# A change to a kernel

A Trainium2 kernel in raw Bass. Each change is traced through the code before it is run; then its result is given, and at the end why.

## The inputs

From the reference program:

~~~python
D_MODEL = 2048
BATCH = 1
SEQ = 256
DEPTH = 1
CTX_LEN = 256
GRID_W = 64
HEAD_DIM = 128
ATT_W = (3 * D_MODEL) // 4
N_Q_HEADS = ATT_W // HEAD_DIM
N_KV_HEADS = 4
Q_PER_KV = N_Q_HEADS // N_KV_HEADS
KV_W = N_KV_HEADS * HEAD_DIM
FNET_W = D_MODEL // 4
N_FNET_GROUPS = 4
FNET_GROUP = FNET_W // N_FNET_GROUPS
ROPE_THETA = 10000.0
ROPE_AXIS_DIM = HEAD_DIM // 2
ROPE_NFREQ = ROPE_AXIS_DIM // 2
Q_BLOCK = 128
EPS = 1e-6
OFF_Q = 0
OFF_K = OFF_Q + ATT_W
OFF_V = OFF_K + KV_W
OFF_ZA = OFF_V + KV_W
OFF_UB = OFF_ZA + ATT_W
OFF_ZB = OFF_UB + FNET_W
OFF_GA = OFF_ZB + FNET_W
OFF_GB = OFF_GA + D_MODEL
IN_W = OFF_GB + D_MODEL
R_ZA = 0
R_UB = OFF_UB - OFF_ZA
R_ZB = OFF_ZB - OFF_ZA
R_GA = OFF_GA - OFF_ZA
R_GB = OFF_GB - OFF_ZA
SB_HEADS = 16
SB_HEAD_DIM = 128
SB_BLOCK = 128
GDN_HEADS = 16
GDN_K_DIM = 128
GDN_V_DIM = 128
GDN_CONV = 4
GDN_CHUNK = 64
D_FF = -(-8 * D_MODEL // (3 * 256)) * 256
D_SB = SB_HEADS * SB_HEAD_DIM
D_GDN_K = GDN_HEADS * GDN_K_DIM
def setup_inputs(seed=0):
    out = dict(first_inputs(seed))
    for name, value in second_inputs(seed + 1).items():
        if name != "x":
            out[name + "_2"] = value
    return out
def setup_inputs(seed=0):
    import zlib
    import numpy as np
    out = dict(_drawn_inputs(seed))
    spreads = {}
    factors = {'ctx': 3.473,
     'b_ada': 8.0,
     'norm_g': 8.0,
     'q_norm_g': 8.0,
     'k_norm_g': 8.0,
     'final_g': 5.395,
     'b_mod_2': 2.756,
     'norm1_w_2': 8.0,
     'q_norm_w_2': 26.307,
     'k_norm_w_2': 28.749,
     'o_norm_w_2': 8.0,
     'norm2_w_2': 8.0}
    for name, (base, spread) in spreads.items():
        noise = np.random.default_rng([zlib.crc32(name.encode()), seed]).standard_normal(out[name].shape)
        drawn = base * np.exp(spread * noise) if base else spread * noise
        out[name] = __import__('jax').numpy.asarray(drawn.astype(out[name].dtype))
    for name, factor in factors.items():
        out[name] = (out[name] * factor).astype(out[name].dtype)
    return out
~~~

## The kernel

This version passes the check below. Parts that the changes do not touch are left out, as marked.

~~~python
import itertools
from collections import deque
from contextlib import ExitStack
import numpy as np
import concourse.bass as bass
from concourse import mybir
ACT = mybir.ActivationFunctionType
ALU = mybir.AluOpType
AX = mybir.AxisListType
F32 = mybir.dt.float32
F32R = mybir.dt.float32r
BF16 = mybir.dt.bfloat16
I32 = mybir.dt.int32
EPS = 1e-6
# ... lines 15 to 22 stand in the diff
MARGIN = 1.2
# ... lines 24 to 30 stand in the diff
N_K1 = 2048
K_TRI, K_TRII, K_MASK, K_M1, K_MNEG, K_SBM = 256, 384, 512, 1280, 1536, 1792
N_K2 = 1920
class Count:
    def __init__(self, handle):
        self.handle, self.value = handle, 0
    def add(self, n, when):
        self.value += n
        return [(self, self.value, when)]
def expected(tokens):
    return max((t[2] for t in tokens), default=0.0)
class Queue:
    def __init__(self, done, tail):
        self.ops, self.done, self.seen, self.time, self.tail = [], done, {}, 0.0, tail
    def wait(self, tokens):
        self.time = max(self.time, expected(tokens))
        for count, value, _ in tokens:
            if self.seen.get(count, 0) < value:
                self.seen[count] = value
                self.ops.append((count, value))
    def put(self, fn, needs, tell=True, cost=0.1):
        self.wait(needs)
        self.time += cost
        if not tell:
            self.ops.append(fn)
            return None
        count = self.done
        self.ops.append(lambda e: fn(e).then_inc(count.handle, 1))
        return count.add(1, self.time + self.tail)
    def mark(self):
        return [(self.done, self.done.value, self.time)]
# ... lines 62 to 67 left out
class Store:
    def __init__(self, items, reserve=0):
        self.free = deque((x, []) for x in items)
        self.reserve = reserve
        self.leaving, self.left = [], []
    def take(self):
        while len(self.free) <= self.reserve:
            yield None
        return self.free.popleft()
    def give(self, item, tokens):
        to = self.left if any(item is x for x in self.leaving) else self.free
        to.append((item, tokens))
    def retire(self, items):
        self.leaving = items
        old, self.free = self.free, deque()
        for x in old:
            self.give(*x)
def block_kernel(nc, src, out):
    es = ExitStack()
    sem = lambda name: Count(es.enter_context(nc.semaphore(name)))
    base = 16512
    place = lambda name, shape, dtype, at: nc.alloc_sbuf_tensor_at(name, shape, dtype, offset=base + at)
    at = 0
    RAW = [place(f"raw{i}", [128, 1024], F32, at + 4096 * i) for i in range(NR)]
    at += 4096 * NR
    HI = [place(f"whi{i}", [128, 1024], F32R, at + 4096 * i) for i in range(NH)]
    at += 4096 * NH
    LO = [place(f"wlo{i}", [128, 1024], F32R, at + 4096 * i) for i in range(NL)]
    at += 4096 * NL
    a_h = at
    HL = place("act", [128, 2, 2, 16, 256], F32R, at)
    H, L = HL[:, 0, :, :, :], HL[:, 1, :, :, :]
    at += 65536
    a_c = at
    XC = place("xc", [128, 16, 512], F32, a_c)
    KT = place("k_t", [128, 4, 512], F32, a_c)
    V = place("v_tok", [128, 4, 512], F32, a_c + 8192)
    PB = [place(f"prob{i}", [128, 2, 512], F32, a_c + 16384 + 4096 * i) for i in range(2)]
    PTB = [place(f"prob_t{i}", [128, 4, 256], F32, a_c + 24576 + 4096 * i) for i in range(2)]
    MHL = place("m_act", [128, 2, 16, 256], F32R, a_c)
    MH, ML = MHL[:, 0, :, :], MHL[:, 1, :, :]
    XS = place("xs", [128, 16, 256], F32, a_h + 16384)
    TX2 = [place(f"tx2_{i}", [128, 512], F32, a_c + 2048 * i) for i in range(4)]
    TX = [place(f"tx{i}", [128, 256], F32, a_c + 8192 + 1024 * i) for i in range(8)]
    MA = place("merge_a", [128, 16, 256], F32, a_c)
    OB = place("out_b", [128, 16, 256], F32, a_c + 16384)
    HR = place("h_res", [128, 16, 256], F32, a_c + 16384)
    FHL = place("ff_act", [128, 2, 6, 256], F32R, a_c)
# ... lines 116 to 121 stand in the diff
    K2 = place("k2", [128, N_K2 - 256], F32, a_k + 1024)
    KB = place("kb", [128, 256], BF16, a_k + 1024 + 4 * (N_K2 - 256))
    at += 8192
    COLS = place("cols", [128, N_COLS], F32, at)
    at += 4 * N_COLS
# ... lines 127 to 133 stand in the diff
    BETA = place("beta", [128, 2, 16], F32, at)
    G = place("g", [128, 2, 16], F32, at + 128)
    GB = place("g_bias", [128, 3, 16], F32, at + 256)
    EA = place("ea", [128, 16], F32, at + 448)
    DTB = place("dtb", [128, 16], F32, at + 512)
    at += 576
    SM = [place(f"small{i}", [128, 8], F32, at + 32 * i) for i in range(32)]
    at += 1024
    T2 = [place(f"t2_{i}", [128, 512], F32, at + 2048 * i) for i in range(6)]
    T2R = [place(f"t2r_{i}", [128, 512], F32R, at + 2048 * i) for i in range(6)]
    T2R += [place(f"tx2r_{i}", [128, 512], F32R, a_c + 2048 * i) for i in range(4)]
    def rounded(tile):
        return next(r for t, r in zip(T2 + TX2, T2R) if t is tile)
    at += 2048 * 6
    n1 = (229344 - base - at) // 1024
    T1 = [place(f"t1_{i}", [128, 256], F32, at + 1024 * i) for i in range(n1)]
# ... lines 150 to 152 left out
    PE, AC, DV, GP, SP = (Queue(sem(n), tail) for n, tail in
                          (("pe", 0.22), ("act", 0.12), ("dve", 0.12), ("pool", 0.02), ("sp", 0.1)))
    raw_in = [sem(f"raw_in{i}") for i in range(NR)]
    banks = Store(PS)
    t1 = Store(T1)
    t2 = Store(T2)
# ... lines 159 to 164 left out
    col = lambda i, n=1: COLS[:, i:i + n]
    eps = col(C_EPS)
    def k2(i, n=128):
        return K2[:, i - 256:i - 256 + n]
    def size(x):
        n = 1
        for d in x.shape[1:]:
            n *= d
        return n
    psum = lambda x: isinstance(x.tensor, bass.PSumTensorHandle)
    column = lambda x: x is not None and not isinstance(x, float)
    table = ["tanh"]
    def ln_table():
        if table[0] != "ln":
            table[0] = "ln"
            AC.put(lambda e: e.preload_act_table_set("natural_log_exp_and_others"), [], tell=False, cost=1.28)
    def act(o, i, func, needs, scale=1.0, bias=None, accum=None):
        kw = {"scale": scale}
        load = 0.0
        if func == ACT.Ln:
            ln_table()
        elif func == ACT.Tanh and table[0] != "tanh":
            table[0], load = "tanh", 1.29
        if bias is not None:
            kw["bias"] = bias
        if accum is not None:
            kw["accum_out"] = accum
        cost = load + (0.05 if psum(i) else 0.11) + size(o) / 1210 + 0.09 * (column(scale) + column(bias) + (accum is not None))
        return AC.put(lambda e: e.activation(o, i, func, **kw), needs, cost=cost)
    def copy(o, i, needs, scale=1.0):
        return act(o, i, ACT.Copy, needs, scale=scale)
    def copy_v(o, i, needs):
        return DV.put(lambda e: e.tensor_copy(o, i), needs, cost=0.07 + size(o) * (0.00104 if psum(i) else 0.00052))
    def tt(o, a, b, op, needs, q=None):
        return (q or DV).put(lambda e: e.tensor_tensor(o, a, b, op), needs, cost=max(0.4, size(o) * 0.0036) if q else 0.07 + size(o) * 0.00104)
    def ts(o, a, s1, op0, needs, s2=None, op1=None, q=None):
        cost = 0.4 if q else (0.07 + 0.06 * column(s1) + size(o) * (0.00104 if psum(a) else 0.00052))
        if op1 is None:
            return (q or DV).put(lambda e: e.tensor_scalar(o, a, s1, None, op0), needs, cost=cost)
        return (q or DV).put(lambda e: e.tensor_scalar(o, a, s1, s2, op0, op1), needs, cost=cost)
    def stt(o, a, s, b, op0, op1, needs, accum=None):
# ... lines 206 to 213 stand in the diff
    def flip_blocks(o, i, needs):
        return DV.put(lambda e: e.transpose(o, i), needs, cost=0.1 + size(o) * 0.00104)
    def dma(o, i, count, needs=(), q=None):
# ... lines 217 to 223 stand in the diff
    def hop(tokens):
        if expected(tokens) > PE.time + 0.05:
            yield [(c, v, when - MARGIN) for c, v, when in tokens]
    def split(kt, s, full, needs, scale=1.0):
        h, l = s[0](kt), s[1](kt)
        yield from hop(needs)
        t = copy(h, full, needs, scale)
        yield from hop(t)
        if scale == 1.0:
            u = lo_part(l, full, h, needs + t)
        else:
            u = stt(l, full, scale, h.bitcast(F32), ALU.mult, ALU.subtract, needs + t)
        return t + u
# ... lines 237 to 243 left out
    def mm_lo(u, w, rhs, last, needs, tell):
        o = u.out if u.width == 512 else u.bank[:, 256:512]
        return mm(o, w, rhs[1], False, last, needs, tell=tell)
    def join(bank, tok):
        x, f = yield from t1.take()
        yield from hop(tok + f)
        c = copy(x[:, :], bank[:, 0:256], tok + f)
# ... lines 251 to 254 left out
    pair = lambda j: (lambda kt: H[:, j, kt, :], lambda kt: L[:, j, kt, :])
    U, W = pair(0), pair(1)
    def rsqrt_cols(y, v, t, needs):
        k = ts(y.bitcast(I32), v.bitcast(I32), -0.5, ALU.mult, needs, float(0x5F3759DF), ALU.add, q=GP)
        for _ in range(3):
            k = tt(t, y, y, ALU.mult, k, q=GP)
            k = tt(t, t, v, ALU.mult, k, q=GP)
            k = ts(t, t, -0.5, ALU.mult, k, 1.5, ALU.add, q=GP)
            k = tt(y, y, t, ALU.mult, k, q=GP)
# ... lines 264 to 268 left out
    def rsqrt_from(y, v, w, k):
        k = act(y, y, ACT.Exp, k, scale=-0.5)
        j = act(w, y, ACT.Square, k)
        yield j
        j = stt(w, v, -0.5, w, ALU.mult, ALU.mult, j)
        return stt(y, w, 1.5, y, ALU.add, ALU.mult, j + k)
    jobs = []
    def step():
        moved = False
        for j in list(jobs):
            if j[1] <= PE.time:
                try:
                    toks = next(j[0])
                    j[1] = expected(toks) + MARGIN if toks else PE.time
                    moved = moved or bool(toks)
                except StopIteration:
                    jobs.remove(j)
                    moved = True
        return moved
    def rest():
        if not step():
            later = [j[1] for j in jobs if j[1] > PE.time]
            if later:
                PE.time = min(later)
    def start(gen, n=0):
        for _ in range(n):
            next(gen)
        jobs.append([gen, 0.0])
# ... lines 297 to 301 left out
    def settle():
        n = 0
        while jobs:
            rest()
            n += 1
            assert n < 9000, "jobs do not end"
    def grab_bank():
        n = 0
        while not banks.free:
            rest()
            n += 1
            assert n < 900, "no bank"
        return banks.free.popleft()
    banks.reserve = 1
    stream = []
    ring = {"hi": 0, "raw": 0}
    class Unit:
        def __init__(self, width, rhs, after, gate=None):
# ... lines 320 to 324 left out
    def add(item):
        stream.append(item)
    def gemm(name, weights, pieces, rhs, after, width=256, kt0=0, gate=None):
# ... lines 328 to 330 left out
        for p in pieces:
            add({"kind": "G", "src": weights(k, p), "cols": 128 * p, "unit": u,
                 "kts": list(range(k, k + p)), "last": n - 1, "kt0": kt0})
            k += p
        return u
    pe_free = {}
    raw_free = {}
    def issue(i):
        it = stream[i]
        if it["kind"] in "GSBM":
            r = ring["raw"]
            ring["raw"] += 1
            it["raw"] = r
            s = r % NR
            needs = raw_free[r - NR] if r >= NR else []
            dst = RAW[s][:, 0:it["cols"]]
            if "shape" in it:
                dst = dst.rearrange("p (a b) -> p a b", a=it["shape"])
            it["in"] = dma(dst, it["src"], raw_in[s], needs)
        elif it["kind"] == "L":
            it["run"]()
# ... lines 352 to 358 stand in the diff
            c = it["cols"]
            raw = RAW[it["raw"] % NR][:, 0:c]
            hi, lo = HI[n % NH][:, 0:c], LO[n % NL][:, 0:c]
            t = copy(hi, raw, it["in"] + (pe_free["hi", n - NH] if n >= NH else []))
            u = lo_part(lo, raw, hi, it["in"] + t + (pe_free["lo", n - NL] if n >= NL else []))
            it["hi"], it["lo"] = t, u
            raw_free[it["raw"]] = t + u
        elif kind == "M":
            kt, half = it["kt"], it["half"]
            raw = RAW[it["raw"] % NR][:, 0:1024]
            a = ACC[:, 1024 * half:1024 * half + 1024]
            w = CA[:, it["vec"], kt:kt + 1]
            key = ("acc", half)
            if kt == 0:
                t = ts(a, raw, w, ALU.mult, it["in"] + state.get(key, []) + state["c_act"])
            else:
                t = stt(a, raw, w, a, ALU.mult, ALU.add, it["in"] + state[key])
            state[key] = t
            raw_free[it["raw"]] = t
        elif kind == "F":
            n = ring["hi"]
            ring["hi"] += 1
            it["n"] = n
            hi, lo = HI[n % NH], LO[n % NL]
            key = ("acc", it["half"])
            a = ACC[:, 1024 * it["half"]:1024 * it["half"] + 1024]
            t = copy(hi[:, :], a, state[key] + pe_free["hi", n - NH])
            u = lo_part(lo[:, :], a, hi[:, :], t + pe_free["lo", n - NL])
            it["hi"], it["lo"] = t, u
            state[key] = t + u
    state = {}
    def piece(it):
        kind = it["kind"]
        if kind == "G":
            run_gemm(it)
        elif kind == "X":
            it["run"]()
        elif kind in "SBF":
            it["pe"](it)
        if kind in "GSBF":
            step()
    def ready(rhs, kt):
        n = 0
        while True:
            x = rhs(kt)
            if x[1] is not None:
                return x
            rest()
            n += 1
            assert n < 2000, "operand is never queued"
    def run_gemm(it):
        u = it["unit"]
        n = it["n"]
        hi, lo = HI[n % NH], LO[n % NL]
        if u.bank is None:
            n_ = 0
            while u.gate and not u.gate():
                rest()
                n_ += 1
                assert n_ < 2000, "gate stays shut"
            u.bank, free = grab_bank()
            PE.wait(free)
        PE.wait(it["hi"])
        count = 0
        for j, kt in enumerate(it["kts"]):
            x, needs = ready(u.rhs, it["kt0"] + kt)
            mm_hi(u, hi[:, 128 * j:128 * j + 128], x, kt == 0, needs)
            count += 2
            if count >= CALLS:
                step()
                count = 0
        last = None
        for j, kt in enumerate(it["kts"]):
            x, needs = u.rhs(it["kt0"] + kt)
            w = lo[:, 128 * j:128 * j + 128]
            end = j == len(it["kts"]) - 1
            last = mm_lo(u, w, x, kt == it["last"], it["lo"], end)
            count += 1
            if count >= CALLS and not end:
                step()
                count = 0
        pe_free[("hi", n)] = pe_free[("lo", n)] = last
        if it["kts"][-1] == it["last"]:
            u.after(u.bank, last)
    def together(units, weights, groups=((0, 4), (4, 4), (8, 4), (12, 4)), parts=None):
        units = [Unit(*u) for u in units]
        out = []
        for k, n in groups:
            counts = parts[n] if parts else [2] * (len(units) // 2)
            out.append([{"kind": "B", "src": weights(i, m, slice(128 * k, 128 * k + 128 * n)), "shape": m, "cols": 128 * m * n,
                         "pe": run_group, "units": units[i:i + m], "kts": range(k, k + n)}
                        for m, i in zip(counts, itertools.accumulate(counts, initial=0))])
        return out
    def run_group(it):
        n = it["n"]
        hi, lo = HI[n % NH], LO[n % NL]
        last = None
        at = 0
        for u in it["units"]:
            if it["kts"][0] == 0:
                u.bank, free = grab_bank()
                PE.wait(free)
            for kt in it["kts"]:
                x, needs = ready(u.rhs, kt)
                w = slice(at, at + 128)
# ... lines 464 to 478 stand in the diff
            if 0 <= i + AHEAD < n:
                prepare(i + AHEAD)
            if i >= 0 and not first:
                piece(stream[i])
        stream.clear()
    l_cols, l_k1, l_k2, l_misc, l_spill = (sem(n) for n in ("l_cols", "l_k1", "l_k2", "l_misc", "l_spill"))
    l_xc = [sem(f"l_xc{i}") for i in range(4)]
    def first_loads():
        state["cols"] = dma(COLS[:, :], src["cols"], l_cols)
    def act_c():
# ... lines 489 to 503 stand in the diff
        state["c_act"] = toks
# ... lines 505 to 553 stand in the diff
        bank, f = yield from banks.take()
        for kt in range(16):
            sq, g = yield from t2.take()
            x = XC[:, kt, :]
            if kt % 2:
                t = tt(sq[:, :], x, x, ALU.mult, state["xc"][kt // 4] + g)
            else:
                t = act(sq[:, :], x, ACT.Square, state["xc"][kt // 4] + g)
            t = mm(bank[:, :], ones, sq[:, :], kt == 0, kt == 15, t + f + state["k1"], tell=True)
            t2.give(sq, t)
        state["squares"] = bank, t
    def norm_in():
        bank, t = state["squares"]
        v, f = yield from t2.take()
        yield t
        t = ts(v[:, :], bank[:, :], 1.0 / 2048, ALU.mult, t + f, EPS, ALU.add)
# ... lines 570 to 573 left out
        t2.give(v, r)
        t2.give(w, r)
        state["r_in"] = y, r
        scale_x(0)
    def tiles_of(j):
        return range(GROUPS[j][0], sum(GROUPS[j]))
    def scale_x(j):
        y, r = state["r_in"]
        for kt in tiles_of(j):
            state["xr", kt] = tt(XC[:, kt, :], XC[:, kt, :], y[:, :], ALU.mult, r)
        if j == len(GROUPS) - 1:
            t2.give(y, state["xr", 15])
    operand = {}
# ... lines 587 to 607 stand in the diff
        else:
            state["xc_read"] = toks
    def halves(x):
        return x, x[:, 0, :], x[:, 1, :]
    def rhs_u(kt):
        return halves(HL[:, :, 0, kt, :]), operand.get(("u", kt))
    def rhs_both(kt):
        return (None, H[:, :, kt, :], L[:, :, kt, :]), operand.get(("u", kt))
    kv_tok = {}
    def swap_halves(o, i, count, needs):
        dma(o[0:64, :], i[64:128, :], count, needs)
        return dma(o[64:128, :], i[0:64, :], count)
    def k_job(kv, bank, tok):
# ... lines 621 to 623 left out
        c = copy(kg[:, :], bank[:, :], f + tok, scale=col(C_KG))
# ... lines 625 to 629 left out
        bank, f = yield from banks.take()
        t = mm(bank[:, :], ones, sq[:, :], True, True, t + f, tell=True)
        v = ts(sq[:, :], bank[:, :], 1.0 / 128, ALU.mult, t, EPS, ALU.add)
# ... lines 633 to 639 left out
        while "xc_read" not in state:
            yield None
        free = state["xc_read"]
# ... lines 643 to 645 left out
        d = tt(KT[:, kv, 256:512], kg[:, 256:512], y[:, 256:512], ALU.mult, r + free)
# ... lines 647 to 652 left out
    def v_job(kv, bank, tok):
        vt, f = yield from t2.take()
        c = copy(vt[:, :], bank[:, :], tok + f)
        banks.give(bank, c)
        yield c
        while "xc_read" not in state:
            yield None
        bank, f = yield from banks.take()
        PE.wait(f)
# ... lines 662 to 664 left out
        o = copy(V[:, :, 128 * kv:128 * kv + 128], bank[:, :].rearrange("p (k d) -> p k d", k=4), t + state["xc_read"])
# ... lines 666 to 668 left out
    def silu_job(key, bank, tok):
# ... lines 670 to 672 left out
        a = act(w[:, :], x[:, :], ACT.Tanh, a + f, scale=0.5)
        yield from hop(a)
        a = stt(x[:, :], w[:, :], 1.0, x[:, :], ALU.add, ALU.mult, a)
        t1.give(w, a)
        gate_tile[key] = x, a
    def q_job(h, bank, tok):
# ... lines 679 to 683 left out
        c = copy(qg[:, 0:256], qg[:, 0:256], s, scale=col(C_QG))
# ... lines 685 to 688 left out
        bank, f = yield from banks.take()
        PE.wait(f + s)
# ... lines 691 to 694 left out
        k = ts(v, bank[:, 0:2], 1.0 / 128, ALU.mult, t + f, EPS, ALU.add)
# ... lines 696 to 698 left out
        r = ts(y, y, QS, ALU.mult, r, q=GP)
# ... lines 700 to 706 left out
        while ("k", kv) not in kv_tok:
# ... lines 708 to 710 left out
        for i in range(2):
# ... lines 712 to 714 left out
            m = DV.put(lambda e, o=mx[:, i:i + 1], x=bank: e.tensor_reduce(o, x[:, :], axis=AX.X, op=ALU.max), t + r, cost=0.62)
            m = stt(mx[:, i:i + 1], mx[:, i:i + 1], -1.0, y[:, i:i + 1], ALU.mult, ALU.mult, m)
            yield from hop(m)
            e = act(p[:, i, :], bank[:, :], ACT.Exp, m + fp, scale=y[:, i:i + 1], bias=mx[:, i:i + 1], accum=su[:, i:i + 1])
# ... lines 719 to 721 left out
        k = DV.put(lambda e, o=v, x=su: e.reciprocal(o, x), e)
        n = []
        for i in range(2):
            n += ts(p[:, i, :], p[:, i, :], v[:, i:i + 1], ALU.mult, k, 0.5, ALU.mult)
# ... lines 726 to 729 left out
        for x in range(2):
            bank, f = yield from banks.take()
            PE.wait(f)
# ... lines 733 to 739 left out
            if x == 0:
                t_ = copy(o, bank[:, :], t + fp)
# ... lines 742 to 747 left out
        while ("za", h) not in gate_tile or ("v", kv) not in kv_tok:
            yield None
        bank, f = yield from banks.take()
        for kt in range(4):
# ... lines 752 to 757 left out
        operand["w", h] = yield from split(h, W, z[:, 0:256], a)
        t1.give(z, operand["w", h])
        if h == 11:
            state["attn_done"] = t
    def fourier_job(g, bank, tok):
        u, c = yield from join(bank, tok)
        yield c
        bank, f = yield from banks.take()
        PE.wait(f + c)
# ... lines 767 to 770 left out
        c = copy(a[:, :], bank[:, :], t + f)
        banks.give(bank, c)
        yield c
        while ("zb", g) not in gate_tile:
            yield None
        bank, f = yield from banks.take()
        PE.wait(f + c)
# ... lines 778 to 787 left out
        operand["w", 12 + g] = yield from split(12 + g, W, z[:, 0:256], a)
        t1.give(z, operand["w", 12 + g])
        if g == 3:
            state["fourier_done"] = t
    def tanh_job(key, bank, tok):
        w, a = yield from join(bank, tok)
        yield from hop(a)
        gate_tile[key] = w, act(w[:, :], w[:, :], ACT.Tanh, a, scale=0.5)
    def gated_job(key, bank, tok, done):
        x, t = yield from join(bank, tok)
        while key not in gate_tile:
# ... lines 799 to 801 left out
        a = stt(x[:, :], w[:, :], 1.0, x[:, :], ALU.add, ALU.mult, t + a)
# ... lines 803 to 810 left out
    def merge1_b(n):
        def done(w, a):
# ... lines 813 to 815 left out
            operand["m", n] = yield from split(n, M_pair, w[:, 0:256], t + state["attn_done"], 0.5)
            t1.give(w, operand["m", n])
        return done
    def rhs_m(kt):
        return halves(MHL[:, :, kt, :]), operand.get(("m", kt))
    def rhs_p(kt):
        return halves(HL[:, :, 1, kt, :]), operand.get(("w", kt))
    def add_scaled(o, bank, g, x, needs):
        t = stt(o, bank[:, 256:512], g, x, ALU.mult, ALU.add, needs)
        return stt(o, bank[:, 0:256], g, o, ALU.mult, ALU.add, t)
    def out1_job(n, bank, tok):
        x = XS[:, n, :]
        t = add_scaled(x, bank, MOD[:, M_GATE, n:n + 1], x, tok + state["xs_in"] + state["sec", M_GATE])
# ... lines 829 to 832 left out
        b = copy(sq[:, 256:512], sq[:, 0:256], a, scale=MOD[:, M_FG, n:n + 1])
# ... lines 834 to 836 left out
        elif n < 15:
            while ("sum", n - 1) not in state:
# ... lines 839 to 846 left out
    def boundary1():
        settle()
        for n in range(16):
            del operand["u", n]
        acc, sq = state["sum"], state["sq"]
        bank, f = grab_bank()
        other, fo = grab_bank()
        take = lambda s: s.free.popleft()
# ... lines 855 to 858 left out
        mm(bank[:, m2], ones, acc[:, m2], True, False, state["sum", 14] + f)
        tn = mm(bank[:, m2], ones, sq[:, m2], False, True, state["sum", 15], tell=True)
        mm(other[:, m1], ones, acc[:, m1], True, False, fo)
        t = mm(other[:, m1], ones, sq[:, m1], False, True, tell=True)
        k = act(y[:, m2], bank[:, m2], ACT.Ln, tn + fy, scale=1.0 / 2048, bias=col(C_E2))
        j = ts(v[:, m2], bank[:, m2], 1.0 / 2048, ALU.mult, k + fv, EPS * EPS, ALU.add)
# ... lines 865 to 867 left out
        k = ts(v[:, m1], other[:, m1], 1.0 / 2048, ALU.mult, t, EPS, ALU.add)
# ... lines 869 to 883 left out
    def operands(pair, name, x, a, b, r, needs):
        late = None
        for n in range(17):
# ... lines 887 to 891 left out
            if late:
                n_, u_, h_ = late
# ... lines 894 to 897 left out
            late = n, u, h
    def x2_job(y, r1, last):
        toks = last
        for n in range(16):
            x = XS[:, n, :]
            toks = stt(x, x, col(C_FG + n), y[:, 0:256], ALU.mult, ALU.mult, r1 + last)
# ... lines 904 to 938 left out
        for slot, vec, bias, w in secs:
# ... lines 940 to 1019 left out
        needs = state["p_last"]
# ... lines 1021 to 1032 left out
        needs = state["fourier_done"] + state["attn_done"]
# ... lines 1034 to 1041 left out
    def more_tiles():
        free = PE.mark()
# ... lines 1044 to 1067 left out
    def sb_k(h, bank, tok):
# ... lines 1069 to 1075 left out
        PE.wait(f + s)
# ... lines 1077 to 1086 left out
    def sb_v(h, bank, tok):
# ... lines 1088 to 1090 left out
        PE.wait(f + c)
# ... lines 1092 to 1097 left out
    def sb_main(h):
        keys = [(n, h) for n in ("qn", "kg", "rk", "vt")]
        while any(k not in gate_tile for k in keys):
# ... lines 1101 to 1103 left out
        bank, f = yield from banks.take()
        idb, neg = KB[:, 0:128], KB[:, 128:256]
        PE.wait(f + tq + tk + state["k2"])
# ... lines 1107 to 1135 left out
        bank, f = yield from banks.take()
        PE.wait(f + b)
# ... lines 1138 to 1149 left out
        bank, f = yield from banks.take()
        PE.wait(f + w + tv)
# ... lines 1152 to 1159 left out
    def ba_pe(it):
        n = it["n"]
        hi, lo = HI[n % NH], LO[n % NL]
        bank, f = grab_bank()
        PE.wait(f + it["hi"] + it["lo"])
        o = bank[0:32, 0:256]
        for kt in range(16):
# ... lines 1167 to 1170 left out
            last = mm(o, lo[:, w], x[1], False, kt == 15, tell=kt == 15)
        pe_free["hi", n] = pe_free["lo", n] = last
        start(ba_job(bank, last))
    def ba_job(bank, tok):
# ... lines 1175 to 1178 left out
        bank, f = yield from banks.take()
        PE.wait(c + f)
# ... lines 1181 to 1201 left out
        bank, f = yield from banks.take()
        PE.wait(f + k)
# ... lines 1204 to 1260 left out
    def inverse(h, l, c):
# ... lines 1262 to 1269 left out
        for n in range(6):
# ... lines 1271 to 1286 left out
            elif n == 4:
                yield xk
                bank, f = yield from banks.take()
                PE.wait(f + xk)
# ... lines 1291 to 1298 left out
        bank, f = yield from banks.take()
# ... lines 1300 to 1304 left out
    def gdn_main(h):
# ... lines 1306 to 1328 left out
        PE.wait(f + f2 + kin)
# ... lines 1330 to 1361 left out
        bank, f = yield from banks.take()
        PE.wait(f + b)
# ... lines 1364 to 1375 left out
        bank, f = yield from banks.take()
        PE.wait(f + tv)
# ... lines 1378 to 1385 left out
        bank, f = yield from banks.take()
# ... lines 1387 to 1391 left out
        bank, f = yield from banks.take()
# ... lines 1393 to 1397 left out
        bank, f = yield from banks.take()
# ... lines 1399 to 1406 left out
        bank, f = yield from banks.take()
        PE.wait(f + uk)
# ... lines 1409 to 1433 left out
        bank, f = yield from banks.take()
        PE.wait(f + c)
# ... lines 1436 to 1449 left out
    def pa_job(n, bank, tok):
# ... lines 1451 to 1455 left out
        free = []
        while not free:
            yield None
            free = [f for y, f in store.left if y is item]
# ... lines 1460 to 1491 left out
        needs = [t for h in range(16) for t in operand["ob", h]]
        state["h_in"] = dma(HR[:, :, :], spill, l_spill, needs + state["spilled"])
    def out2_job(n, bank, tok):
# ... lines 1495 to 1504 left out
        elif n < 15:
            while ("sum2", n - 1) not in state:
# ... lines 1507 to 1513 left out
    def boundary2():
        settle()
        acc, sq = state["sum2"], state["sq2"]
        bank, f = grab_bank()
        mm(bank[:, 0:256], ones, acc[:, :], True, False, state["sum2", 14] + f)
        t = mm(bank[:, 0:256], ones, sq[:, :], False, True, state["sum2", 15], tell=True)
        t1.give(sq, t)
        y, fy = t1.free.popleft()
        w, fw = t1.free.popleft()
        j = act(y[:, :], bank[:, 0:256], ACT.Ln, t + fy, scale=1.0 / 2048, bias=eps)
        k = ts(acc[:, :], bank[:, 0:256], 1.0 / 2048, ALU.mult, j, EPS, ALU.add)
        banks.give(bank, k)
        root = rsqrt_from(y[:, :], acc[:, :], w[:, :], j + k + fw)
        next(root)
        k = stt(MOD[:, M_A2, :], MOD[:, M_MOD + 4, :], 1.0, col(C_N2, 16), ALU.add, ALU.mult, state["sec", M_MOD + 4])
        r = result(root)
        t1.give(acc, r)
        t1.give(w, r)
        start(u2_job(y, r + k + state["sec", M_MOD + 3]), 8)
    def u2_job(y, needs):
        yield from operands(W, "u2", HR, M_A2, M_MOD + 3, y[:, :], needs)
        t1.give(y, operand["u2", 15])
    ff_hi = lambda kt: H[:, 0, kt, :] if kt < 16 else FH[:, kt - 16, :]
    ff_lo = lambda kt: L[:, 0, kt, :] if kt < 16 else FL[:, kt - 16, :]
    def up_job(half, i, bank, tok):
        x, t = yield from join(bank, tok)
        while ("wg", half, i) not in gate_tile:
            yield None
        w, a = gate_tile.pop(("wg", half, i))
# ... lines 1543 to 1545 left out
        operand["ff", half, i] = yield from split(i, (ff_hi, ff_lo), w[:, :], a + state.get("down", []), 0.5)
        t1.give(w, operand["ff", half, i])
    def down_job(half, n, bank, tok):
        x = HR[:, n, :]
        g = MOD[:, M_MOD + 5, n:n + 1]
        if half == 0:
            k = add_scaled(x, bank, g, x, tok + state["sec", M_MOD + 5])
# ... lines 1553 to 1568 left out
    def enter2():
        load_k2()
        more_tiles()
        state["on"] = ts(MOD[:, M_ON, 0:1], col(C_ON), 0.5, ALU.mult, [])
    add({"kind": "X", "run": boundary1})
    add({"kind": "X", "run": enter2})
# ... lines 1575 to 1578 left out
        def after(b, t, n=n):
# ... lines 1580 to 1586 left out
        def after(b, t, h=h, x=x):
# ... lines 1588 to 1602 left out
        def after(b, t, h=h, x=x):
# ... lines 1604 to 1613 left out
    for j in range(4):
        stream.extend(first[j])
    add({"kind": "B", "src": src["w_ba"], "cols": 512, "pe": ba_pe})
# ... lines 1617 to 1628 left out
    add({"kind": "X", "run": retire_tiles})
# ... lines 1630 to 1637 left out
        def after(b, t, n=n):
# ... lines 1639 to 1649 left out
    for n in range(16):
# ... lines 1651 to 1653 left out
        if n == 8:
            add({"kind": "X", "run": reload_h})
    add({"kind": "X", "run": ln_table})
# ... lines 1657 to 1659 left out
    add({"kind": "X", "run": boundary2})
    tile_d = lambda n, half: lambda k, p: src["w_down"][n, :, 128 * (22 * half + k):128 * (22 * half + k + p)]
    ff_both = lambda kt: HL[:, :, 0, kt, :] if kt < 16 else FHL[:, :, kt - 16, :]
    rhs_ff = lambda half: lambda kt: (halves(ff_both(kt)), operand.get(("ff", half, kt)))
    def feed(half, i, x):
        def after(b, t):
            start((up_job if x else lambda half, i, b, t: silu_job(("wg", half, i), b, t))(half, i, b, t))
        if half == 0 and i < 2:
            return 256, rhs_u2, after
        gemm(f"w{'gu'[x]}{half}_{i}", tile_o(("w_gate", "w_up")[x])(22 * half + i), HALVES, rhs_u2, after)
# ... lines 1670 to 1672 left out
    for j in range(4):
        stream.extend(first[j])
    for half in range(2):
        for i in range(0 if half else 2, 22):
            feed(half, i, 0)
            feed(half, i, 1)
        for n in range(16):
            gemm(f"wd{half}_{n}", tile_d(n, half), (8, 7, 7), rhs_ff(half),
                 lambda b, t, n=n, half=half: start(down_job(half, n, b, t)))
    assert next(m_next, None) is None
    flow()
    settle()
    SP.wait(state["stored"])
    with nc.Block() as block:
        @block.tensor
        def _(e):
            PE.play(e)
# ... lines 1690 to 1696 left out
        def _(e):
            GP.play(e)
# ... lines 1699 to 1702 left out
def _constants():
    f = np.float32
    k1 = np.zeros((128, N_K1), f)
    k1[:, K_ID:K_ID + 128] = np.eye(128)
    k1[:, K_ONE:K_ONE + 128] = 1
    inv = 10000.0 ** (-np.arange(32) / 32)
    pos = np.stack([np.repeat(np.arange(4.0), 64), np.tile(np.arange(64.0), 4)])
    ang = (pos[:, None, :] * inv[None, :, None]).reshape(64, 256)
    k1[:, K_CT:K_CT + 256] = np.concatenate([np.cos(ang), np.cos(ang)])
    k1[:, K_ST:K_ST + 256] = np.concatenate([-np.sin(ang), np.sin(ang)])
    a = 2 * np.pi * (np.outer(np.arange(256), np.arange(256)) % 256) / 256
    for i in range(2):
        k1[:, K_DFT + 512 * i:K_DFT + 512 * i + 256] = np.cos(a)[128 * i:128 * i + 128]
        k1[:, K_DFT + 512 * i + 256:K_DFT + 512 * i + 512] = -np.sin(a)[128 * i:128 * i + 128]
    b = 2 * np.pi * (np.outer(np.arange(128), np.arange(128)) % 128) / 128
    s = 0.5 / np.sqrt(256 * 128)
    k1[:, K_CS:K_CS + 128] = np.cos(b) * s
    k1[:, K_CS + 128:K_CS + 256] = np.sin(b) * s
    k2 = np.zeros((128, N_K2 - 256), f)
    i, j = np.meshgrid(np.arange(128), np.arange(128), indexing="ij")
    put = lambda at, x: k2.__setitem__((slice(None), slice(at - 256, at - 256 + x.shape[1])), x)
    put(K_TRI, i > j)
    put(K_TRII, i <= j)
    for n, s in enumerate((2, 4, 8, 16, 32, 64)):
        put(K_MASK + 128 * n, j // s == (i // s ^ 1))
    put(K_M1, np.concatenate([(i % 2 == 0) & (j == i + 1), (i % 2 == 1) & (j == i - 1)], 1))
    put(K_MNEG, np.concatenate([np.where(i > j, f(-1e30), f(0)), np.zeros((128, 128), f)], 1))
    put(K_SBM, np.where(i >= j, f(-1e30), f(0)))
    return k1, k2
def _lay_out(x):
    perm = np.concatenate([np.arange(0, 32), np.arange(64, 96), np.arange(32, 64), np.arange(96, 128)])
    tiles = lambda w: np.ascontiguousarray(
# ... lines 1735 to 1741 left out
    d["w1"] = np.concatenate([t, r])
    d["w_proj"] = tiles(np.concatenate([x["w_proj_a"][0], x["w_proj_b"][0]]))
    d["w_out"] = tiles(x["w_out"][0])
    w2 = x["w_in_2"][0]
    d["w2"] = tiles(np.concatenate([w2[:, :14336], w2[:, 14368:]], 1))
    d["w_ba"] = np.ascontiguousarray(w2[:, 14336:14368].reshape(16, 128, 32).transpose(1, 0, 2)).reshape(128, 512)
    for n, k in (("p_a", "p_a_2"), ("p_b", "p_b_2"), ("w_out2", "w_out_2"), ("w_gate", "w_gate_2"), ("w_up", "w_up_2"),
                 ("w_down", "w_down_2")):
        d[n] = tiles(x[k][0])
    d["a_log"], d["dt_bias"] = x["a_log_2"], x["dt_bias_2"]
    d["w_ada"] = x["w_ada"][0]
    d["w_mod"] = x["w_mod_2"][0]
    fm = lambda a: a[0].reshape(256, 16, 128).transpose(2, 1, 0)
    d["xc"] = np.ascontiguousarray(np.concatenate([fm(x["x"]), fm(x["ctx"])], 2))
    cols = np.zeros((128, N_COLS), np.float32)
    def put(at, a):
        cols[:, at:at + a.shape[1]] = a
    for at, n in ((C_C, "c"), (C_CC, "c_ctx"), (C_C2, "c_2"), (C_BADA, "b_ada"), (C_NG, "norm_g"), (C_FG, "final_g"),
                  (C_BMOD, "b_mod_2"), (C_N1, "norm1_w_2"), (C_N2, "norm2_w_2"), (C_QN, "q_norm_w_2"), (C_KN, "k_norm_w_2"),
                  (C_ON, "o_norm_w_2")):
        put(at, vec(x[n].reshape(-1)))
# ... lines 1763 to 1769 stand in the diff
    return d
def kernel(**inputs):
    import concourse.bacc as bacc
    from concourse.bass_utils import run_bass_kernel_spmd
    x = {k: np.asarray(v) for k, v in inputs.items()}
    arrays = _lay_out(x)
    nc = bacc.Bacc("TRN2", target_bir_lowering=False, num_devices=1)
    src = {k: nc.dram_tensor("in_" + k, v.shape, F32, kind="ExternalInput").ap() for k, v in arrays.items()}
    src["spill"] = nc.dram_tensor("spill", (128, 16, 256), F32).ap()
    src["scratch"] = nc.dram_tensor("scratch", (16, 256), F32).ap()
    out = nc.dram_tensor("out_0_dram", (2048, 256), F32, kind="ExternalOutput").ap()
    block_kernel(nc, src, out)
    r = run_bass_kernel_spmd(nc, [{"in_" + k: v for k, v in arrays.items()}], core_ids=[0])
    return np.ascontiguousarray(r.results[0]["out_0_dram"].T).reshape(1, 256, 2048)
~~~

## The check

Each version is built for the chip and then run in the instruction-level simulator with its race detector on. The run must end, and the outputs must be finite and agree with the reference within bounds. A version can fail by a data race, a semaphore race, a deadlock, NaN or inf, wrong values, a read of memory that it has not written, or a refusal by the build. The simulator fills memory that was never written with NaN and refuses most reads of bytes that still belong to an earlier tile.

## Change 1, to the kernel above

~~~diff
--- before.py
+++ after.py
@@ -15,8 +15,9 @@
 QS = 128 ** -0.5
 NR, NH, NL = 7, 5, 4
 HEADS = 5
-S_PLACE = (1, 3), (1, 5), (1, 7), (2, 7), (2, 11), (2, 15), (3, 3), (3, 7), (3, 11), (3, 15), (4, 3), (4, 7), (4, 15), (4, 15)
+S_PLACE = (1, 3), (1, 6), (1, 9), (2, 4), (2, 7), (2, 10), (2, 13), (3, 4), (3, 7), (3, 10), (3, 13), (4, 4), (4, 6), (4, 7), (4, 7)
 KV_FIRST = 7
+S_COST = 0.15
 V_LATE, Z_LATE = 1, 1
 R_Q, R_GATE, R_OUT, R_MIX, R_PROJ, R_FF = 1.08, 1.08, 1.0, 0.3, 1.0, 1.0
 CALLS = 4
@@ -24,7 +25,7 @@
 AHEAD = 3
 LOADS = 8
 C_C, C_CC, C_C2, C_BADA, C_NG, C_FG, C_BMOD, C_N1, C_N2 = 0, 16, 32, 48, 96, 112, 128, 224, 240
-C_QG, C_KG, C_QN, C_KN, C_ON, C_SEL, C_EPS, C_E2, C_CONV = 256, 257, 258, 259, 260, 261, 263, 264, 272
+C_QG, C_KG, C_QN, C_KN, C_ON, C_EPS, C_E2, C_SEL, C_CONV = 256, 257, 258, 259, 260, 261, 262, 264, 272
 N_COLS = C_CONV + 192
 M_SX, M_AX, M_SC, M_AC, M_GATE, M_MOD, M_A1, M_A2, M_ON, M_FG = 0, 1, 2, 3, 4, 5, 11, 12, 13, 14
 K_ID, K_ONE, K_CT, K_ST, K_DFT, K_CS = 0, 128, 256, 512, 768, 1792
@@ -116,6 +117,7 @@
     FH, FL = FHL[:, 0, :, :], FHL[:, 1, :, :]
     at += 32768
     ACC = place("acc", [128, 2048], F32, at)
+    CW = place("c_wide", [128, 16, 32], F32, at)
     at += 8192
     a_k = at
     K1 = place("k1", [128, N_K1], F32, a_k)
@@ -127,7 +129,6 @@
     MOD = place("mod", [128, 16, 16], F32, at)
     at += 1024
     ONER = place("one_r", [128, 128], F32R, at + 384)
-    CS = place("c_split", [128, 16, 4], F32R, at)
     CA = place("c_act", [128, 2, 16], F32, at + 256)
     TRIR = place("tri_r", [128, 128], F32R, at + 384 + 512)
     at += 384 + 1024
@@ -206,8 +207,8 @@
         kw = {} if accum is None else {"accum_out": accum}
         return DV.put(lambda e: e.scalar_tensor_tensor(o, a, s, b, op0, op1, **kw), needs,
                       cost=0.07 + size(o) * 0.00104 + 0.06 * column(s))
-    def mm(o, w, x, start, stop, needs=(), tell=False):
-        cost = 2 * max(0.107, size(o) / 1200) if x.dtype == F32 else size(o) / 2265 + 0.005
+    def mm(o, w, x, start, stop, needs=(), tell=False, cost=None):
+        cost = cost or 2 * max(0.107, size(o) / 1200) if x.dtype == F32 else cost or size(o) / 2265 + 0.005
         return PE.put(lambda e: e.matmul(o, w, x, start=start, stop=stop), needs, tell, cost)
     def flip(o, i, needs=(), tell=False):
         return PE.put(lambda e: e.transpose(o, i, ident), needs, tell, 0.109)
@@ -217,7 +218,7 @@
         q = q or SP
         q.wait(needs)
         q.ops.append(lambda e: e.dma_start(o, i).then_inc(count.handle, 16))
-        q.time += max(0.65, size(o) * 4 * 128 / 360e3)
+        q.time += max(0.65, size(o) * 4 * 128 / 335e3)
         return count.add(16, q.time + 2.0)
     def lo_part(o, full, hi, needs):
         return tt(o, full, hi.bitcast(F32), ALU.subtract, needs)
@@ -352,7 +353,7 @@
     def prepare(i):
         it = stream[i]
         kind = it["kind"]
-        if kind in "GSB":
+        if kind in "GB":
             n = ring["hi"]
             ring["hi"] += 1
             it["n"] = n
@@ -464,15 +465,21 @@
                 mm_hi(u, hi[:, w], x, kt == 0, needs + it["hi"])
                 last = mm_lo(u, lo[:, w], x, kt == 15, it["lo"], kt == it["kts"][-1])
                 at += 128
+                if kt != it["kts"][-1]:
+                    step()
             if kt == 15:
                 u.after(u.bank, last)
             step()
         pe_free[("hi", n)] = pe_free[("lo", n)] = last
     def flow():
         n = len(stream)
+        at = 0
         for i in range(-LOADS, n):
-            if 0 <= i + LOADS < n:
-                issue(i + LOADS)
+            while at <= min(i + LOADS, n - 1):
+                if stream[at]["kind"] in "GSBM" and ring["raw"] >= NR and ring["raw"] - NR not in raw_free:
+                    break
+                issue(at)
+                at += 1
             first = i >= 0 and stream[i]["kind"] == "X"
             if first:
                 piece(stream[i])
@@ -489,15 +496,14 @@
         cols = state["cols"]
         big, _ = t1.free.popleft()
         toks = []
+        zero = GP.put(lambda e: e.memset(CW[:, :, :], 0.0), [], cost=0.6)
         for i, c in enumerate((C_C, C_CC, C_C2)):
             t = act(big[:, 16 * i:16 * i + 16], col(c, 16), ACT.Tanh, cols, scale=0.5)
             t = stt(big[:, 64 + 16 * i:80 + 16 * i], big[:, 16 * i:16 * i + 16], 1.0, col(c, 16), ALU.add, ALU.mult, t)
             f = big[:, 128 + 16 * i:144 + 16 * i]
             t = ts(f, big[:, 64 + 16 * i:80 + 16 * i], 0.5, ALU.mult, t)
             if i < 2:
-                h = CS[:, :, 2 * i]
-                a = copy(h, f, t)
-                toks += a + lo_part(CS[:, :, 2 * i + 1], f, h, a + t)
+                toks += copy(CW[:, :, i], f, t + zero)
             if i != 1:
                 j = 0 if i == 0 else 1
                 toks += copy(CA[:, j, :], f, t)
@@ -505,49 +511,57 @@
         t = tt(MOD[:, M_FG, :], col(C_FG, 16), col(C_FG, 16), ALU.mult, cols)
         ts(MOD[:, M_FG, :], MOD[:, M_FG, :], EPS, ALU.add, t)
         t1.give(big, toks)
-    GROUPS = ((0, 2), (2, 2), (4, 4), (8, 4), (12, 4))
+    GROUPS = ((0, 2), (2, 4), (6, 4), (10, 4), (14, 2))
     def s_pe(it):
         sec, j, kts = it["sec"], it["j"], it["kts"]
-        c = 128 * GROUPS[j][1]
-        if kts[0] == 0:
-            state["rows", sec], free = grab_bank()
+        n = GROUPS[j][1]
+        if "s_bank" not in state:
+            state["s_bank"], free = grab_bank()
             PE.wait(free)
             PE.wait(state["c_act"])
-        b = state["rows", sec]
-        n = it["n"]
-        PE.wait(it["hi"])
-        last = None
-        for x, w in ((0, HI[n % NH]), (1, LO[n % NL])):
-            if x:
-                PE.wait(it["lo"])
-            for k, kt in enumerate(kts):
-                last = mm(b[0:4, 0:c], CS[:, kt, :], w[:, c * k:c * k + c], kt == 0 and x == 0, kt == 15 and x == 1,
-                          tell=(kt == kts[-1] and x == 1))
-        pe_free[("hi", n)] = pe_free[("lo", n)] = last
+        if kts[0] == 0:
+            n_ = 0
+            while state.get(("s_free", sec), []) is None:
+                rest()
+                n_ += 1
+                assert n_ < 900, "half a bank is never free"
+            PE.wait(state.get(("s_free", sec), []))
+            state["s_free", sec] = None
+        o = state["s_bank"][:, 256 * sec:256 * sec + 256]
+        w = RAW[it["raw"] % NR]
+        PE.wait(it["in"])
+        for q in range(4):
+            k = q if n == 2 else q // 2
+            last = mm(o[32 * q:32 * q + 32, :], CW[:, kts[k], :], w[:, 256 * q:256 * q + 256], kts[0] == 0, kts[-1] == 15,
+                      tell=q == 3, cost=S_COST)
+        raw_free[it["raw"]] = state["acc", 0] = last
         if kts[-1] == 15:
-            start(s_cols(j, sec, b, last))
-    def s_cols(j, sec, bank, tok):
+            start(s_cols(j, sec, o, last))
+    def s_cols(j, sec, half, tok):
         k, n = GROUPS[j]
-        rows, f = yield from t2.take()
-        t = copy(rows[0:4, 0:128 * n], bank[0:4, 0:128 * n], tok + f)
+        rows, f = yield from t1.take()
+        yield from hop(tok + f)
+        t = copy(rows[:, :], half, tok + f)
         yield t
         last = None
         for b in range(n):
-            last = mm(bank[:, 2 * b:2 * b + 2], rows[0:4, 128 * b:128 * b + 128], COLS[0:4, C_SEL:C_SEL + 2], True, True, t,
+            x, sel = (b, 0) if n == 2 else (b % 2, 1 + b // 2)
+            last = mm(half[:, 2 * b:2 * b + 2], rows[:, 128 * x:128 * x + 128], col(C_SEL + 2 * sel, 2), True, True, t,
                       tell=b == n - 1)
-        t2.give(rows, last)
+        t1.give(rows, last)
         toks = []
         for s in range(2):
             bias = col(C_BADA + 16 * (1 - sec) + k, n)
-            i = bank[:, 0:2 * n].rearrange("p (b s) -> p s b", s=2)[:, s, :]
+            i = half[:, 0:2 * n].rearrange("p (b s) -> p s b", s=2)[:, s, :]
             slot = (M_AX, M_SX)[sec] + 2 * s
             o = MOD[:, slot, k:k + n]
             t = tt(o, i, bias, ALU.add, last)
             toks += t
             if sec == 0:
                 toks += stt(o, o, 1.0, col(C_NG + k, n), ALU.add, ALU.mult, t)
-        banks.give(bank, toks)
-        state["mod", sec, j] = toks
+        state["s_free", sec] = state["mod", sec, j] = toks
+        if sec == 1 and j == len(GROUPS) - 1:
+            banks.give(state["s_bank"], toks + state["mod", 0, j])
         if sec == 1:
             start(h_group(j))
     def squares():
@@ -587,21 +601,25 @@
     def h_group(j):
         while ("xr", GROUPS[j][0]) not in state:
             yield None
-        for kt in tiles_of(j):
-            toks = []
-            for s in range(2):
+        scale = state["mod", 0, j] + state["mod", 1, j]
+        yield from hop(scale + state["xr", tiles_of(j)[0]])
+        late = []
+        for kt in (*tiles_of(j), None):
+            made = []
+            for s in range(2 if kt is not None else 0):
                 u, f = yield from t1.take()
                 a, b = MOD[:, M_AX + 2 * s, kt:kt + 1], MOD[:, M_SX + 2 * s, kt:kt + 1]
                 x = XC[:, kt, 256 * s:256 * s + 256]
-                needs = state["xr", kt] + state["mod", 0, j] + state["mod", 1, j]
-                yield from hop(needs)
-                h = act(H[:, s, kt, :], x, ACT.Identity, needs, scale=a, bias=b)
-                t = act(u[:, :], x, ACT.Identity, f + needs, scale=a, bias=b)
-                yield from hop(t)
-                l = lo_part(L[:, s, kt, :], u[:, :], H[:, s, kt, :], t + h)
+                h = act(H[:, s, kt, :], x, ACT.Identity, state["xr", kt] + scale, scale=a, bias=b)
+                made.append((kt, s, u, h, act(u[:, :], x, ACT.Identity, f, scale=a, bias=b)))
+            toks = []
+            for kt_, s, u, h, t in late:
+                l = lo_part(L[:, s, kt_, :], u[:, :], H[:, s, kt_, :], t + h)
                 t1.give(u, l)
                 toks += h + l
-            operand["u", kt] = toks
+            if late:
+                operand["u", kt_] = toks
+            late = made
             yield None
         if j < len(GROUPS) - 1:
             scale_x(j + 1)
@@ -1763,7 +1781,9 @@
     put(C_QG, x["q_norm_g"].reshape(128, 1)[perm])
     put(C_KG, x["k_norm_g"].reshape(128, 1)[perm])
     put(C_CONV, x["conv_w_2"][0].reshape(4, 48, 128).transpose(2, 1, 0).reshape(128, 192))
-    cols[0:4, C_SEL:C_SEL + 2] = [[1, 0], [1, 0], [0, 1], [0, 1]]
+    for q in range(4):
+        for at in (C_SEL, C_SEL + 2 + 2 * (q % 2)):
+            cols[32 * q:32 * q + 2, at:at + 2] = np.eye(2)
     cols[:, C_EPS], cols[:, C_E2] = EPS, EPS * EPS
     d["cols"] = cols
     d["k1"], d["k2"] = _constants()
~~~

### Trace

1. The hunks in order.
   - S_PLACE gets 15 entries, and S_COST is added.
   - C_EPS, C_E2 and C_SEL move to 261, 262 and 264.
   - CW [128,16,32] F32 is laid over ACC, and CS goes.
   - `mm` takes a cost, and `dma` gets a slower estimate.
   - `prepare` no longer splits S items into HI/LO.
   - `run_group` steps more often, and `flow` issues loads only when a raw slot has been released.
   - `act_c` zeroes CW and fills two of its 32 columns.
   - GROUPS is regrouped. `s_pe` runs F32 matmuls into four quadrants of half a bank, and both sections share `state["s_bank"]`.
   - `s_cols` works in its half.
   - `h_group` is pipelined by one tile.
   - The selector constants are rewritten.

2. Column indices. C_SEL needs three pairs, 264 to 269, and C_CONV starts at 272. C_EPS and C_E2 at 261 and 262 are set by name. Nothing overlaps.

3. Is CW written before PE reads it? `zero = GP.put(... memset(CW[:, :, :], 0.0) ...)` covers all 16×32 elements. `copy(CW[:, :, i], f, t + zero)` follows it, its token enters `c_act`, and `s_pe` does `PE.wait(state["c_act"])`. PE therefore sees the memset through ACT. This closes.

4. CW covers ACC columns 0 to 511, which lie in half 0. M at kt 0 writes `a` after `state.get(key, [])`, and `s_pe` sets `state["acc", 0] = last`. That protects every S item already emitted. It would not protect an S item emitted after an M item was prepared, since `prepare` runs 3 ahead. The placing of M items is left out, so no finding rests on it.

5. Operand shapes. For n = 2, kts has 4 entries, k = q, and each 256-column slice holds one kt. For n = 4, kts has 2 entries, k = q // 2, and quadrants q = 0..3 hold blocks 01, 23, 01, 23. Each output is 32 partitions at 0, 32, 64 or 96, with 32 stationary columns, which are legal column tiles. CW and RAW are both F32, so the types match.

6. Does the selection add the right rows? `cols[32 * q:32 * q + 2, at:at + 2] = np.eye(2)` uses C_SEL for all q and C_SEL + 2 + 2(q % 2) by parity. Block b of n = 4 uses x = b % 2 and sel = 1 + b // 2, so blocks 0 and 1 take q = 0, 2 and blocks 2 and 3 take q = 1, 3. This agrees with step 5. The other 30 rows per quadrant are zero because CW is zero there, and all 128 rows of `half` have been written.

7. Can `flow` stop feeding? With only S items, pieces 0..i-1 are done before item i, so raws up to i + 6 may be issued, and `prepare(i + 3)` finds its item. G and B free their raw slot in `prepare`, which is earlier still. `it["in"]` exists before it is read. RAW reuse waits for `raw_free`, which for S is the fourth matmul's token. PE completes matmuls in program order, so that token covers all four. This closes.

8. `h_group`: can an operand be overwritten or left out? Each tile makes two `u` tiles, and the previous pair is subtracted on the next trip; the trip with None finishes the last pair. The second `act` has only `f`, but the first `act` on the same ACT queue has already waited for xr and scale. `lo_part` waits for t + h. At most four t1 tiles are held. This closes.

9. Now the shared bank. `o = state["s_bank"][:, 256 * sec:256 * sec + 256]`: sec 0 has bytes 0 to 1023 and sec 1 has 1024 to 2047 of one 2 KiB bank. Both use all four quadrants. A start matmul is `kts[0] == 0`, on each of q = 0..3. The Trainium skill (PSUM) says such a matmul clears the written bits of the whole bank in each quadrant that it writes. Data stay, but the next matmul without start overwrites. Is any accumulation open when another start arrives in this bank?

10. Case one, the sections' items alternate. Sec 0 item 0 starts and writes its columns. Sec 1 item 0 starts and clears sec 0's bits in all four quadrants. Sec 0 item 1 has start False and overwrites item 0's partial sums, so four kts (n = 2) or two (n = 4) are lost.

11. Case two, all of sec 0 and then all of sec 1. Sec 1's first start finds sec 0 complete, and no sum is lost there. But `s_cols(j, 0, ...)` is started after sec 0's last item, and it issues `mm(half[:, 2 * b:2 * b + 2], ..., True, True, t, ...)`. That writes 128 partitions, so it clears all four quadrants, sec 1's columns included. When is it issued? The first `next` takes a t1 tile and meets `hop(tok + f)`. The token is 0.22 past PE.time, so it yields. Sec 1 item 0 may then run, and the step after it emits the copy. `yield t` holds the job until the copy's expected end plus MARGIN, 1.2. An S item's load is 512 KiB, about 1.56 us at the new rate, so the transposing matmuls fall about one or two S items later.

12. Numbers for group 0: each section has 4 items (kts 0-3, 4-7, 8-11, 12-15). The selector matmuls of sec 0 fall after sec 1 item 1 or near it. Sec 1 item 2 has start False and finds its bits clear, so it overwrites what kts 0 to 7 gave. Does some gate hold sec 1 back until sec 0's `s_cols` is done? `while state.get(("s_free", sec), []) is None` looks only at the same sec, and on the first trip returns []. It does not look at the other section. Groups 1 to 3 have 8 items per section, which widens the window, and sec 0 of group j+1 is likewise exposed to sec 1's `s_cols` of group j.

13. The exact placing of S items is left out, so it might be that other items fill the gap between sections. S_PLACE positions reach 13 in groups with 16 items and 7 in groups with 8, which suggests single insertions between S items, not a long gap at each section change. The per-section `s_free` also presumes that the sections overlap.

14. A second hazard is in the same bank. `copy(rows[:, :], half, tok + f)` on ACT and the DVE `tt(o, i, bias, ...)` read sec 0's half, while PE may write sec 1's half. No wait orders them, because PE waits only for its own section. The skill calls any two engines on one bank and quadrant a collision, whether or not the columns differ. Whether the detector counts disjoint columns is not shown by the code. The bytes themselves are ordered by `s_free` per half.

15. Bank release: `banks.give(state["s_bank"], toks + state["mod", 0, j])` comes once, at the last sec 1. Sec 0's `mod` is set earlier, as sec 0's job was started earlier. Nothing leaks.

16. Ranking. The start flags clear the neighbour's bits under either item order, and the lost partial sums feed M_AX/M_SX, which scale and shift every token: finite but wrong. The bank collision comes second, since whether it is reported depends on the detector's granularity. A pass would need every `s_cols` to fall outside the other section's open sum. The forecast is wrong values.

Verdict before the run: it gives wrong values (chance of passing: 32 in 100).

### Result

The version failed with a data race.

~~~text
PsumBankConflict: PSUM bank conflict (core 0): Activation READ(ps1) and the earlier PE WRITE(ps1) both use PSUM bank 1, partitions 0-31, and nothing orders them: the earlier instruction is PE instruction #37 and engine Activation is only synchronized with PE instructions through #32.
Prior Instruction I-230 :  PE Matmult wait:S[raw_in5]>=16 out=[dt.float32@ps1_set+256:[[512, 32], [1, 256]]] in=[dt.float32@raw5_54_set:[[1024, 128], [1, 256]], dt.float32@c_wide_92_set+128:[[512, 128], [1, 32]]] start_tensor_calc=False stop_tensor_calc=False tile_size=(128, 32) tile_position=(0, 0) 
Current Instruction I-17538 : ACT Activation wait:S[pe]>=20 out=[dt.float32@t1_1_155_set:[[256, 128], [1, 256]]] in=[dt.float32@ps1_set:[[512, 128], [1, 256]], 0, 1, 0] func=ActivationFunctionType.Copy  update:S[act]++1
~~~

## Trying a fix

Step 14 found this collision. ACT's copy reads section 0 in ps1 and has waited only for pe>=20, which covers PE through #32; PE #37 writes section 1 at ps1+256. Separate banks per section and group also remove the clearing in steps 9 to 12.

~~~diff
--- before.py
+++ after.py
@@ -516,17 +516,10 @@
         sec, j, kts = it["sec"], it["j"], it["kts"]
         n = GROUPS[j][1]
-        if "s_bank" not in state:
-            state["s_bank"], free = grab_bank()
+        if kts[0] == 0:
+            state["rows", sec], free = grab_bank()
             PE.wait(free)
             PE.wait(state["c_act"])
-        if kts[0] == 0:
-            n_ = 0
-            while state.get(("s_free", sec), []) is None:
-                rest()
-                n_ += 1
-                assert n_ < 900, "half a bank is never free"
-            PE.wait(state.get(("s_free", sec), []))
-            state["s_free", sec] = None
-        o = state["s_bank"][:, 256 * sec:256 * sec + 256]
+        bank = state["rows", sec]
+        o = bank[:, 0:256]
         w = RAW[it["raw"] % NR]
         PE.wait(it["in"])
@@ -537,7 +530,8 @@
         raw_free[it["raw"]] = state["acc", 0] = last
         if kts[-1] == 15:
-            start(s_cols(j, sec, o, last))
-    def s_cols(j, sec, half, tok):
+            start(s_cols(j, sec, bank, last))
+    def s_cols(j, sec, bank, tok):
         k, n = GROUPS[j]
+        half = bank[:, 0:256]
         rows, f = yield from t1.take()
         yield from hop(tok + f)
@@ -560,7 +554,6 @@
             if sec == 0:
                 toks += stt(o, o, 1.0, col(C_NG + k, n), ALU.add, ALU.mult, t)
-        state["s_free", sec] = state["mod", sec, j] = toks
-        if sec == 1 and j == len(GROUPS) - 1:
-            banks.give(state["s_bank"], toks + state["mod", 0, j])
+        state["mod", sec, j] = toks
+        banks.give(bank, toks)
         if sec == 1:
             start(h_group(j))
~~~

Each section's sum now has a bank that no other engine touches until s_cols has its last token, and the bank returns only with the DVE tokens. The new risk is one more bank in use; the version before the change also took one per section and group, and grab_bank can wait for s_cols. The ACC columns shared with CW remain a risk, since the placing of M items is left out, as do errors hidden behind the first message. Chance of passing: 77 in 100.

The patched version passed the check.

The pass confirms that a bank per section and group removes the reported conflict, and that banks suffice; the patched version was not run on a chip. It is a cure. It gives up the one bank held by both sections, with its `s_free` gate. The clearing was never run to an output, so its removal rests on the code. The pass shows no fault in the ACC columns that the forecast feared.

## Why change 1 failed

The deciding rule goes by bank and 32-partition quadrant, not by byte. The Trainium skill (PSUM) says that a TensorE write against a ScalarE read raises the error even at disjoint columns. On a chip it does harm if the two overlap in time, since colliding readers mostly get wrong data. Before the change, `state["rows", sec], free = grab_bank()` gave each section its own bank.

The trace in hindsight. Step 14 found the pair, then set it aside: "Whether the detector counts disjoint columns is not shown by the code." Step 16 ranked it second. The rule that step 14 itself quotes, whether or not the columns differ, was the granularity to expect of the detector too, and a run with its race detector on stops at an unordered pair, before outputs are compared. The missing wait is visible in `s_pe`: `PE.wait(state.get(("s_free", sec), []))` concerns one section only.

Step 10's alternating order does not occur in group 0. `squares` gives 16 PE tokens and each S item one, so a wait for 20 ends at the fourth S item; with alternation, section 0 would end only at the seventh. Step 11's order is the one that runs.

Steps 11 and 12, where sec 0's selector matmuls clear sec 1's written bits, remain a likely second fault, not run to an output. The patched version lacks it, since those selectors write a bank that holds no other section's sum.

To carry over. When a change packs two jobs' accumulators into halves of one PSUM bank, check that wherever the halves share a quadrant, each engine's access to one half, read or write, is ordered against every other engine's access to the other half, as the collision rule goes by bank and quadrant; check too that no start matmul in such a quadrant falls inside the other half's open sum.
